# A change to a kernel

A Trainium2 kernel in Tile. Each change is traced through the code before it is run; then its result is given, and at the end why.

## The inputs

From the reference program:

~~~python
D_MODEL = 2048
BATCH = 1
SEQ = 512
DEPTH = 1
CHUNK = 64
Q_BLOCK = 128
HEAD_DIM = 64
D_MIX = D_MODEL
N_GROUPS = 4
GROUP_W = D_MIX // N_GROUPS
SB_HEADS = GROUP_W // HEAD_DIM
SB_WINDOW = 1024
DIFF_HEADS = GROUP_W // (2 * HEAD_DIM)
DIFF_WINDOW = 1024
LRU_BLOCKS = 8
LRU_BW = GROUP_W // LRU_BLOCKS
LRU_C = 8.0
LRU_CONV = 4
SC_CONV = 3
D_FF = 2 * D_MODEL
FFN_CONV = 3
N_BUCKETS = 32
MAX_DISTANCE = 128
N_IN_BLOCKS = 11
IN_COLS = N_IN_BLOCKS * GROUP_W
NORM_EPS = 1e-6
NEG_INF = -1e30
kernel_name = "hybrid_parallel_group_stream_encoder"
_drawn_inputs = setup_inputs
def setup_inputs(seed: int = 0) -> dict:
    key = jax.random.key(seed)
    ks = jax.random.split(key, 17)
    f32 = jnp.float32
    nrm = lambda k, s: jax.random.normal(k, s, dtype=f32)
    u = jax.random.uniform(ks[11], (DEPTH, GROUP_W), dtype=f32, minval=0.9, maxval=0.999)
    a0 = u ** (1.0 / LRU_C)
    return {
        "x": nrm(ks[0], (BATCH, SEQ, D_MODEL)),
        "norm_gains": 1.0 + 0.01 * nrm(ks[1], (DEPTH, 4, D_MODEL)),
        "w_in": nrm(ks[2], (DEPTH, D_MODEL, IN_COLS)) * D_MODEL ** -0.5,
        "w_out": nrm(ks[3], (DEPTH, D_MIX, D_MODEL)) * D_MIX ** -0.5,
        "rel_bias": 0.5 * nrm(ks[4], (N_BUCKETS, DIFF_HEADS)),
        "diff_lambda": 0.1 * nrm(ks[5], (DEPTH, 4, HEAD_DIM)),
        "diff_subln_g": 1.0 + 0.01 * nrm(ks[6], (DEPTH, 2 * HEAD_DIM)),
        "lru_conv_w": nrm(ks[7], (DEPTH, LRU_CONV, GROUP_W)) * LRU_CONV ** -0.5,
        "lru_conv_b": 0.01 * nrm(ks[8], (DEPTH, GROUP_W)),
        "lru_w_gate": nrm(ks[9], (DEPTH, 2, LRU_BLOCKS, LRU_BW, LRU_BW)) * LRU_BW ** -0.5,
        "lru_b_gate": 0.01 * nrm(ks[10], (DEPTH, 2, GROUP_W)),
        "lru_lambda": jnp.log(a0) - jnp.log1p(-a0),
        "sc_conv_w": nrm(ks[12], (DEPTH, SC_CONV, GROUP_W)) * SC_CONV ** -0.5,
        "ffn_w_up": nrm(ks[13], (DEPTH, D_MODEL, 2 * D_FF)) * D_MODEL ** -0.5,
        "ffn_conv_w": nrm(ks[14], (DEPTH, FFN_CONV, 2 * D_FF)) * FFN_CONV ** -0.5,
        "ffn_w_down": nrm(ks[15], (DEPTH, D_FF, D_MODEL)) * D_FF ** -0.5,
    }
def setup_inputs(seed=0):
    import zlib
    import numpy as np
    out = dict(_drawn_inputs(seed))
    spreads = {}
    factors = {'norm_gains': 3.023,
     'diff_subln_g': 64.0,
     'lru_conv_b': 15.893,
     'lru_b_gate': 64.0,
     'diff_lambda': 2.903}
    for name, (base, spread) in spreads.items():
        noise = np.random.default_rng([zlib.crc32(name.encode()), seed]).standard_normal(out[name].shape)
        drawn = base * np.exp(spread * noise) if base else spread * noise
        out[name] = __import__('jax').numpy.asarray(drawn.astype(out[name].dtype))
    for name, factor in factors.items():
        out[name] = (out[name] * factor).astype(out[name].dtype)
    return out
~~~

## The kernel

This version passes the check below.

~~~python
from contextlib import ExitStack
import numpy as np
import concourse.bass as bass
import concourse.tile as tile
from concourse import mybir
from concourse._compat import with_exitstack
F32 = mybir.dt.float32
F32R = mybir.dt.float32r
AF = mybir.ActivationFunctionType
ALU = mybir.AluOpType
PSUM = bass.MemoryType.PSUM
DRAM = bass.MemoryType.DRAM
P = 128
S = 512
D = 2048
KT = D // P
FF = 2 * D
EPS = 1e-6
AHEAD = 1000000
ALL = slice(0, S)
HALVES = (slice(0, S // 2), slice(S // 2, S))
NEG = -1e30
LAM_INIT = 0.8 - 0.6
PC = {}
_n = 0
for _name, _w in (("g", 64), ("lru_w", 16), ("lru_b", 4), ("b_gate", 8), ("lam", 4), ("sc_w", 12),
                  ("ffn_w", 192), ("sub_g", 1), ("dl", 256), ("rel", 4)):
    PC[_name] = _n
    _n += _w
NPAR = _n
CI, CT, C1, CJ, CH = 0, 128, 256, 384, 512
NCON = CH + 640
KB = {0: (0, 512), 1: (512, 384), 3: (896, 128), 2: (1024, 256)}
BANKS = ((0, 512, (0,)), (512, 512, (1, 3)), (1024, 256, (2,)))
@with_exitstack
def trunk(ctx: ExitStack, tc: tile.TileContext, xT, params, consts, wgate, w_in, w_out, w_up, w_dn, out):
    nc = tc.nc
    V, A, G, T = nc.vector, nc.scalar, nc.gpsimd, nc.tensor
    ctx.enter_context(tc.manual_schedule(engines={mybir.EngineType.PE}))
    const = ctx.enter_context(tc.tile_pool(name="const", bufs=1))
    act = ctx.enter_context(tc.tile_pool(name="act", bufs=1))
    wp = ctx.enter_context(tc.tile_pool(name="wp", bufs=3))
    big = ctx.enter_context(tc.tile_pool(name="big", bufs=16))
    dram = ctx.enter_context(tc.tile_pool(name="dram", bufs=1, space=DRAM))
    mm = ctx.enter_context(tc.tile_pool(name="mm", bufs=4, space=PSUM))
    pa = ctx.enter_context(tc.tile_pool(name="pa", bufs=4, space=PSUM))
    def mm_tile():
        return mm.tile([P, S], F32, name="mm")
    def pa_tile():
        return pa.tile([P, S], F32, name="pa")
    par = const.tile([P, NPAR], F32, name="par")
    with tc.high_priority(offset=AHEAD):
        nc.sync.dma_start(out=par[:, 0:64], in_=params[:, 0:64])
    con = const.tile([P, CH], F32, name="con")
    eps = const.tile([P, 1], F32, name="eps")
    V.memset(eps, EPS)
    ident = con[:, CI:CI + P]
    ones = con[:, C1:C1 + P]
    flip = con[:, CJ:CJ + P]
    def pc(name, i=0):
        return par[:, PC[name] + i:PC[name] + i + 1]
    def gain(i, k):
        return pc("g", i * KT + k)
    A.preload_act_table_set("natural_log_exp_and_others")
    def chunk(src, pieces=1):
        with tc.high_priority(offset=AHEAD):
            raw = wp.tile([P, 2, S], F32, name="w_raw")
            hi = wp.tile([P, 2, S], F32R, name="w_hi")
            lo = wp.tile([P, 2, S], F32R, name="w_lo")
            for i in range(pieces):
                sl = slice(2 * i // pieces, 2 * (i + 1) // pieces)
                nc.sync.dma_start(out=raw[:, sl], in_=src[:, sl])
                A.copy(out=hi[:, sl], in_=raw[:, sl])
                V.tensor_tensor(out=lo[:, sl], in0=raw[:, sl], in1=hi[:, sl].bitcast(F32), op=ALU.subtract)
        return hi, lo
    beside = {}
    clock = [0]
    def at(block, fn):
        assert block >= clock[0], (block, clock[0])
        beside.setdefault(block, []).append(fn)
    def tick():
        clock[0] += 1
        for fn in beside.pop(clock[0], ()):
            fn()
    def flush():
        while beside:
            tick()
    def matmul3(ps, sh, sl, mh, ml, first, last):
        T.matmul(ps, lhsT=sh, rhs=mh, start=first, stop=False)
        T.matmul(ps, lhsT=sh, rhs=ml, start=False, stop=False)
        T.matmul(ps, lhsT=sl, rhs=mh, start=False, stop=last)
    def group(chunks, hi, lo, order, evac, pool_tile=mm_tile, ts=ALL, before=None, tokens_out=False):
        n = len(chunks)
        w = ts.stop - ts.start
        pss = [pool_tile()[:, 0:w] for _ in range(4)]
        for c in range(n):
            if before is not None:
                before(c)
            fine = before is not None and c == 0
            wh, wl = chunk(chunks[c], 2 if fine else 1)
            for u, kk in ([(u, kk) for kk in range(2) for u in range(4)] if fine else
                          [(u, kk) for u in range(4) for kk in range(2)]):
                us = slice(u * P, (u + 1) * P)
                k = order[2 * c + kk]
                first, last = c == 0 and kk == 0, c == n - 1 and kk == 1
                if tokens_out:
                    matmul3(pss[u], hi[k][:, us], lo[k][:, us], wh[:, kk], wl[:, kk], first, last)
                else:
                    matmul3(pss[u], wh[:, kk, us], wl[:, kk, us], hi[k][:, ts], lo[k][:, ts], first, last)
                if last:
                    with tc.high_priority(offset=AHEAD):
                        more = evac(u, pss[u])
                    if more is not None:
                        more()
                if kk == 1:
                    tick()
    def split(src, hi, lo, scale=None):
        if scale is None:
            A.copy(out=hi, in_=src)
            V.tensor_tensor(out=lo, in0=src, in1=hi.bitcast(F32), op=ALU.subtract)
        else:
            A.activation(out=hi, in_=src, func=AF.Copy, scale=scale)
            V.scalar_tensor_tensor(out=lo, in0=src, scalar=scale, in1=hi.bitcast(F32),
                                   op0=ALU.mult, op1=ALU.subtract)
    def rstd_of(ss, n, dst, tmp):
        w = dst.shape[-1]
        v = tmp()[:, 0:w]
        V.tensor_scalar(out=v, in0=ss, scalar1=1.0 / n, scalar2=EPS, op0=ALU.mult, op1=ALU.add)
        y = tmp()[:, 0:w]
        A.activation(out=y, in_=ss, func=AF.Ln, scale=1.0 / n, bias=eps)
        A.activation(out=y, in_=y, func=AF.Exp, scale=-0.5)
        V.tensor_tensor(out=v, in0=v, in1=y, op=ALU.mult)
        V.tensor_tensor(out=v, in0=v, in1=y, op=ALU.mult)
        V.tensor_scalar(out=v, in0=v, scalar1=-0.5, scalar2=1.5, op0=ALU.mult, op1=ALU.add)
        V.tensor_tensor(out=dst, in0=v, in1=y, op=ALU.mult)
    held_back = []
    def traced():
        return len(nc.cur_bb.bb.instructions)
    def after_act(mark):
        held_back[:] = [i for i in list(nc.cur_bb.bb.instructions)[mark:] if type(i).__name__ == "InstActivation"]
    def order_act(ins):
        for i in held_back:
            if i.name != ins.ins.name:
                tc.add_manual_dep(ins.ins, i.name, mybir.DependencyInfo(
                    mybir.DependencyClass.NoSync, mybir.DependencyReason.DATA), reason="table sets")
        return ins
    act_h = [act.tile([P, S], F32R, name=f"ah{k}") for k in range(KT)]
    act_l = [act.tile([P, S], F32R, name=f"al{k}") for k in range(KT)]
    natural = list(range(KT))
    y_d = [dram.tile([P, S], F32, name=f"y_d{k}") for k in range(KT)]
    x1_d = [dram.tile([P, 4, S], F32, name=f"x1_d{q}") for q in range(4)]
    f_d = dram.tile([4, 640], F32, name="f_d")
    with ExitStack() as ph:
        t2p = ph.enter_context(tc.tile_pool(name="t2p", bufs=8))
        t5p = ph.enter_context(tc.tile_pool(name="t5p", bufs=6))
        ph1 = ph.enter_context(tc.tile_pool(name="ph1", bufs=1))
        sm = ph.enter_context(tc.tile_pool(name="sm", bufs=4))
        def t2(dt=F32):
            return t2p.tile([P, S], dt, name="t2")
        def t515():
            return t2p.tile([P, 515], F32, name="t515", bufs=2)
        def t5(dt=F32):
            return t5p.tile([P, 1280], dt, name="t5")
        def big_tile(dt=F32):
            return big.tile([P, S], dt, name="big")
        ssum = ph1.tile([P, S], F32, name="ssum")
        def load_x(c):
            with tc.high_priority(offset=AHEAD):
                xr = t5()[:, 0:2 * S].rearrange("p (k t) -> p k t", k=2)
                if c > 0:
                    nc.sync.dma_start(out=xr, in_=xT[2 * c:2 * c + 2].rearrange("k p t -> p k t"))
                for kk in range(2):
                    k = 2 * c + kk
                    if c == 0:
                        nc.sync.dma_start(out=xr[:, kk], in_=xT[k])
                    split(xr[:, kk], act_h[k], act_l[k], gain(0, k))
                for kk in range(2):
                    sq = t2()
                    A.activation(out=sq, in_=xr[:, kk], func=AF.Square)
                    if c + kk == 0:
                        G.tensor_copy(out=ssum, in_=sq)
                    else:
                        G.tensor_tensor(out=ssum, in0=ssum, in1=sq, op=ALU.add)
        wg = ph1.tile([P, 8, P], F32, name="wg")
        tri_r = const.tile([P, P], F32R, name="tri_r")
        ones_r = const.tile([P, P], F32R, name="ones_r")
        rstd0 = ph1.tile([P, S], F32, name="rstd0")
        rstd0q = ph1.tile([P, S], F32, name="rstd0q")
        rcol = ph1.tile([P, 4], F32, name="rcol")
        def load_consts():
            nc.sync.dma_start(out=par[:, 64:NPAR], in_=params[:, 64:NPAR])
            nc.sync.dma_start(out=con, in_=consts[:, 0:CH])
            nc.sync.dma_start(out=wg, in_=wgate)
            A.copy(out=tri_r, in_=con[:, CT:CT + P])
            A.copy(out=ones_r, in_=ones)
        def norm0():
            ps = pa_tile()
            T.matmul(ps, lhsT=ones, rhs=ssum, start=True, stop=True)
            with tc.high_priority(offset=AHEAD):
                rstd_of(ps, D, rstd0, t2)
            V.tensor_scalar(out=rstd0q, in0=rstd0, scalar1=0.125, scalar2=0.0, op0=ALU.mult, op1=ALU.add)
        def norm0_columns():
            ps = pa_tile()
            for tb in range(4):
                T.matmul(ps[:, tb:tb + 1], lhsT=rstd0[:, tb * P:(tb + 1) * P], rhs=ident[:, 0:1],
                         start=True, stop=True)
            V.tensor_copy(out=rcol, in_=ps[:, 0:4])
        def first(c):
            for n in ((0, 1) if c == 0 else (c + 1,) if c < 7 else ()):
                load_x(n)
            if c == 2:
                load_consts()
        at(25, norm0)
        at(50, norm0_columns)
        def in_group(g, evac, order=natural, **kw):
            group([w_in[g, c] for c in range(8)], act_h, act_l, order, evac, **kw)
        def mul_rstd(dst, ps, r=None):
            V.tensor_tensor(out=dst, in0=ps, in1=rstd0 if r is None else r, op=ALU.mult)
        def store_y(k, y):
            nc.sync.dma_start(out=y_d[k], in_=y)
        def lru_group(pair, before=None):
            xs, gs = {}, {}
            def evac(u, ps):
                b = 2 * pair + u // 2
                if u % 2 == 0:
                    xs[b] = t515()
                    V.memset(xs[b][:, 0:3], 0.0)
                    mul_rstd(xs[b][:, 3:515], ps)
                else:
                    gs[b] = big_tile()
                    mul_rstd(gs[b], ps)
            in_group(pair, evac, before=before)
            return xs, gs
        lru0 = lru_group(0, first)
        negb = ph1.tile([P, 8], F32, name="negb")
        V.tensor_scalar(out=negb, in0=par[:, PC["b_gate"]:PC["b_gate"] + 8], scalar1=-1.0, scalar2=0.0,
                        op0=ALU.mult, op1=ALU.add)
        lam_ap = par[:, PC["lam"]:PC["lam"] + 4]
        sp8 = ph1.tile([P, 4], F32, name="sp8")
        nsp8 = ph1.tile([P, 4], F32, name="nsp8")
        la_e = ph1.tile([P, 4], F32, name="la_e")
        la_s = ph1.tile([P, 4], F32, name="la_s")
        la_q = ph1.tile([P, 4], F32, name="la_q")
        la_m = ph1.tile([P, 4], F32, name="la_m")
        V.scalar_tensor_tensor(out=la_e, in0=lam_ap, scalar=-1.0, in1=lam_ap, op0=ALU.mult, op1=ALU.max)
        A.activation(out=la_e, in_=la_e, func=AF.Exp, scale=-1.0)
        V.tensor_scalar(out=la_s, in0=la_e, scalar1=2.0, scalar2=0.0, op0=ALU.add, op1=ALU.add)
        V.reciprocal(out=la_s, in_=la_s)
        V.tensor_tensor(out=la_s, in0=la_s, in1=la_e, op=ALU.mult)
        V.tensor_tensor(out=la_q, in0=la_s, in1=la_s, op=ALU.mult)
        V.memset(la_m, 1.0 / 17)
        for n in (15, 13, 11, 9, 7, 5, 3, 1):
            V.tensor_tensor(out=la_m, in0=la_m, in1=la_q, op=ALU.mult)
            V.tensor_scalar(out=la_m, in0=la_m, scalar1=1.0 / n, scalar2=0.0, op0=ALU.add, op1=ALU.add)
        V.tensor_tensor(out=la_m, in0=la_m, in1=la_s, op=ALU.mult)
        V.tensor_scalar(out=la_e, in0=lam_ap, scalar1=-1.0, scalar2=0.0, op0=ALU.mult, op1=ALU.max)
        V.scalar_tensor_tensor(out=sp8, in0=la_m, scalar=2.0, in1=la_e, op0=ALU.mult, op1=ALU.add)
        V.tensor_scalar(out=sp8, in0=sp8, scalar1=8.0, scalar2=0.0, op0=ALU.mult, op1=ALU.add)
        V.tensor_scalar(out=nsp8, in0=sp8, scalar1=-1.0, scalar2=0.0, op0=ALU.mult, op1=ALU.add)
        lm = ph1.tile([P, 2], F32, name="lm")
        lmp = ph1.tile([P, 128], F32, name="lmp")
        dl = PC["dl"]
        for i in range(2):
            V.tensor_tensor(out=lmp[:, i * 64:(i + 1) * 64], in0=par[:, dl + 128 * i:dl + 128 * i + 64],
                            in1=par[:, dl + 128 * i + 64:dl + 128 * i + 128], op=ALU.mult)
            V.reduce_sum(out=lm[:, i:i + 1], in_=lmp[:, i * 64:(i + 1) * 64], axis=mybir.AxisListType.X)
        A.activation(out=lm, in_=lm, func=AF.Exp)
        lam = ph1.tile([P, 1], F32, name="lam")
        V.scalar_tensor_tensor(out=lam, in0=lm[:, 0:1], scalar=LAM_INIT, in1=lm[:, 1:2],
                               op0=ALU.add, op1=ALU.subtract)
        gsub = ph1.tile([P, 1], F32, name="gsub")
        V.tensor_scalar(out=gsub, in0=pc("sub_g"), scalar1=1.0 - LAM_INIT, scalar2=0.0,
                        op0=ALU.mult, op1=ALU.add)
        def lru(pair, xs, gs):
            t0 = clock[0]
            mark = traced()
            keep = {}
            blocks = (2 * pair, 2 * pair + 1)
            def conv():
                for b in blocks:
                    order_act(A.activation(out=gs[b], in_=gs[b], func=AF.Gelu_apprx_tanh))
                after_act(mark)
                for b in blocks:
                    xb = xs[b]
                    xc = t2()
                    V.tensor_scalar(out=xc, in0=xb[:, 0:512], scalar1=pc("lru_w", 4 * b), scalar2=pc("lru_b", b),
                                    op0=ALU.mult, op1=ALU.add)
                    for j in range(1, 4):
                        V.scalar_tensor_tensor(out=xc, in0=xb[:, j:j + 512], scalar=pc("lru_w", 4 * b + j), in1=xc,
                                               op0=ALU.mult, op1=ALU.add)
                    keep[b] = xc
            def gates(b):
                xc = keep[b]
                sig = []
                for gi in range(2):
                    ps = pa_tile()
                    T.matmul(ps, lhsT=wg[:, gi * 4 + b, :], rhs=xc, start=True, stop=True)
                    e = big_tile()
                    order_act(A.activation(out=e, in_=ps, func=AF.Exp, scale=-1.0,
                                           bias=negb[:, gi * 4 + b:gi * 4 + b + 1]))
                    V.tensor_scalar(out=e, in0=e, scalar1=1.0, scalar2=0.0, op0=ALU.add, op1=ALU.add)
                    V.reciprocal(out=e, in_=e)
                    sig.append(e)
                a = big_tile()
                A.activation(out=a, in_=sig[0], func=AF.Exp, scale=nsp8[:, b:b + 1])
                th = sig[0]
                A.activation(out=th, in_=sig[0], func=AF.Tanh, scale=sp8[:, b:b + 1])
                V.tensor_tensor(out=xc, in0=xc, in1=sig[1], op=ALU.mult)
                a2 = sig[1]
                V.tensor_tensor(out=a2, in0=a, in1=a, op=ALU.mult)
                V.scalar_tensor_tensor(out=a2, in0=a2, scalar=1.0, in1=th, op0=ALU.add, op1=ALU.mult)
                keep[b] = (a, a2, xc)
            def scan():
                after_act(mark)
                for b in blocks:
                    a, a2, xc = keep[b]
                    order_act(A.activation(out=a2, in_=a2, func=AF.Sqrt))
                    V.tensor_tensor(out=xc, in0=xc, in1=a2, op=ALU.mult)
                    V.tensor_tensor_scan(out=a, data0=a, data1=xc, initial=0.0, op0=ALU.mult, op1=ALU.add)
                    y = t2()
                    V.tensor_tensor(out=y, in0=a, in1=gs[b], op=ALU.mult)
                    store_y(8 + b, y)
                after_act(mark)
            at(t0 + 1, conv)
            at(t0 + 9, lambda: gates(blocks[0]))
            at(t0 + 13, lambda: gates(blocks[1]))
            at(t0 + 22, scan)
        lru(0, *lru0)
        lru(1, *lru_group(1))
        TT = [ph1.tile([P, S], F32, name=f"TT{h}") for h in range(4)]
        def bias_values():
            onehot = t5()[0:32, 0:640]
            nc.sync.dma_start(out=onehot, in_=consts[0:32, CH:CH + 640])
            fb = t5()[0:4, 0:640]
            for c0, cw in ((0, 512), (512, 128)):
                ps = pa_tile()
                T.matmul(ps[0:4, 0:cw], lhsT=par[0:32, PC["rel"]:PC["rel"] + 4], rhs=onehot[:, c0:c0 + cw],
                         start=True, stop=True)
                V.tensor_copy(out=fb[:, c0:c0 + cw], in_=ps[0:4, 0:cw])
            nc.sync.dma_start(out=f_d, in_=fb)
        at(clock[0] + 26, bias_values)
        def qk_group(g, dst):
            def evac(u, ps):
                t = big_tile()
                mul_rstd(t, ps, rstd0q if u % 2 == 0 else rstd0)
                dst.setdefault(u // 2, []).append(t)
            in_group(g, evac)
        def v_group(g, dst):
            def evac(u, ps):
                t = big_tile()
                A.activation(out=t, in_=ps, func=AF.Copy, scale=rcol[:, u:u + 1])
                dst.append(t)
            in_group(g, evac, tokens_out=True)
        def stick(t0, pr, e, q, k, vs):
            rows = slice(64 * e, 64 * e + 64)
            h = 2 * pr + e
            st = {}
            def mask(t, kb):
                off = KB[kb][0]
                G.affine_select(out=t[:, off:off + P], in_=t[:, off:off + P], pattern=[[1, P]],
                                compare_op=ALU.is_gt, fill=0.0, base=0, channel_multiplier=-1)
            def logits(bank):
                c0, cw, kbs = BANKS[bank]
                if not st:
                    for n in ("na", "sp", "ls"):
                        st[n] = t5()
                    st["sh"], st["sl"] = t5(F32R), t5(F32R)
                na, sp, ls, sh, sl = (st[n] for n in ("na", "sp", "ls", "sh", "sl"))
                z = pa_tile()
                for kb in kbs:
                    off, w = KB[kb]
                    T.matmul(z[:, off - c0:off - c0 + w], lhsT=k[rows, kb * P:(kb + 1) * P],
                             rhs=q[rows, kb * P:512], start=kb == kbs[0], stop=kb == kbs[-1])
                cs = slice(c0, c0 + cw)
                with tc.issue_after(pre[0].ins):
                    A.activation(out=na[:, cs], in_=z[:, 0:cw], func=AF.Abs)
                    A.activation(out=na[:, cs], in_=na[:, cs], func=AF.Exp, scale=-1.0)
                    A.activation(out=na[:, cs], in_=na[:, cs], func=AF.Ln, bias=1.0)
                V.scalar_tensor_tensor(out=sp[:, cs], in0=z[:, 0:cw], scalar=0.0, in1=na[:, cs],
                                       op0=ALU.max, op1=ALU.add)
                for kb in kbs:
                    mask(sp, kb)
                V.scalar_tensor_tensor(out=ls[:, cs], in0=z[:, 0:cw], scalar=0.0, in1=na[:, cs],
                                       op0=ALU.min, op1=ALU.subtract)
                A.copy(out=sh[:, cs], in_=sp[:, cs])
                V.tensor_tensor(out=sl[:, cs], in0=sp[:, cs], in1=sh[:, cs].bitcast(F32), op=ALU.subtract)
            def sums(bank):
                c0, cw, kbs = BANKS[bank]
                cum = pa_tile()
                todo = []
                for kb in kbs:
                    off, w = KB[kb]
                    for part in (st["sh"], st["sl"]):
                        todo.append((off - c0, w, tri_r, part[:, off:off + w]))
                        for k2 in range(kb + 1, 4):
                            o2, w2 = KB[k2]
                            todo.append((off - c0 + w - w2, w2, ones_r, part[:, o2:o2 + w2]))
                for n, (o0, w, stat, mv) in enumerate(todo):
                    T.matmul(cum[:, o0:o0 + w], lhsT=stat, rhs=mv, start=n == 0, stop=n == len(todo) - 1)
                ls = st["ls"][:, c0:c0 + cw]
                V.tensor_tensor(out=ls, in0=ls, in1=cum[:, 0:cw], op=ALU.subtract)
                with tc.issue_after(pre[0].ins):
                    A.activation(out=ls, in_=ls, func=AF.Exp)
                for kb in kbs:
                    mask(st["ls"], kb)
            def values():
                o = pa_tile()
                for kb in range(4):
                    off, w = KB[kb]
                    T.matmul(o[rows, kb * P:512], lhsT=vs[kb][:, 64 * h:64 * h + 64],
                             rhs=st["ls"][:, off:off + w], start=kb == 0, stop=kb == 3)
                if e == 0:
                    ys[pr] = t2()
                A.copy(out=ys[pr][rows], in_=o[rows])
                if e == 1:
                    store_y(pr, ys.pop(pr))
            for n, bank in enumerate((1, 2, 0)):
                at(t0 + n, lambda bank=bank: logits(bank))
            for n, bank in enumerate((2, 1, 0)):
                at(t0 + 7 + n, lambda bank=bank: sums(bank))
            at(t0 + 13, values)
        pre = []
        def preload():
            pre.append(order_act(A.preload_act_table_set("natural_log_exp_and_others")))
        at(clock[0] + 26, preload)
        ys, vs = {}, []
        v_group(2, vs)
        t0 = 0
        for g, prs in ((3, (0, 1)), (4, (2, 3))):
            qk = {}
            qk_group(g, qk)
            t0 = max(t0, clock[0] + 2)
            for i, pr in enumerate(prs):
                for e in range(2):
                    stick(t0, pr, e, qk[i][0], qk[i][1], vs)
                    t0 += 12
        hks = {}
        def bias_load(h):
            hks[h] = t2()
            fv = f_d[h:h + 1, 0:1]
            nc.sync.dma_start(out=hks[h], in_=bass.AP(fv.tensor, fv.offset, [[1, P], [1, S]]))
        def bias_flip(h):
            ps = pa_tile()
            T.matmul(ps, lhsT=flip, rhs=hks.pop(h), start=True, stop=True)
            V.tensor_copy(out=TT[h], in_=ps)
            V.memset(TT[h][0:64, 448:512], NEG)
        def diff(t0, h, q, k, vd):
            st = {}
            def probs(i):
                w = P * (i + 1)
                p, rs = [], []
                for m in range(2):
                    rows = slice(64 * m, 64 * m + 64)
                    lg = pa_tile()
                    T.matmul(lg[:, 0:w], lhsT=q[rows, i * P:(i + 1) * P], rhs=k[rows, 0:w], start=True, stop=True)
                    pt = t2()
                    mx = sm.tile([P, 4], F32, name="mx")
                    V.tensor_tensor_reduce(out=pt[:, 0:w], in0=lg[:, 0:w], in1=TT[h][:, 512 - w:512], scale=1.0,
                                           scalar=-3.0e38, op0=ALU.add, op1=ALU.max, accum_out=mx[:, 0:1])
                    V.tensor_scalar(out=mx[:, 1:2], in0=mx[:, 0:1], scalar1=-1.0, scalar2=0.0,
                                    op0=ALU.mult, op1=ALU.add)
                    with tc.issue_after(pre[0].ins):
                        A.activation(out=pt[:, 0:w], in_=pt[:, 0:w], func=AF.Exp, bias=mx[:, 1:2],
                                     accum_out=mx[:, 2:3])
                    V.reciprocal(out=mx[:, 3:4], in_=mx[:, 2:3])
                    p.append(pt)
                    rs.append(mx)
                V.tensor_tensor(out=rs[1][:, 3:4], in0=rs[1][:, 3:4], in1=lam, op=ALU.mult)
                V.tensor_scalar(out=p[1][:, 0:w], in0=p[1][:, 0:w], scalar1=rs[1][:, 3:4], scalar2=0.0,
                                op0=ALU.mult, op1=ALU.add)
                V.scalar_tensor_tensor(out=p[0][:, 0:w], in0=p[0][:, 0:w], scalar=rs[0][:, 3:4], in1=p[1][:, 0:w],
                                       op0=ALU.mult, op1=ALU.subtract)
                st["p", i] = p[0]
            def flips(i):
                w = P * (i + 1)
                ps = pa_tile()
                for kb in range(i + 1):
                    T.transpose(out=ps[:, kb * P:(kb + 1) * P], in_=st["p", i][:, kb * P:(kb + 1) * P], identity=ident)
                st["at", i] = t2()
                A.copy(out=st["at", i][:, 0:w], in_=ps[:, 0:w])
            def values(i):
                if i == 0:
                    st["o"] = pa_tile()
                for kb in range(i + 1):
                    T.matmul(st["o"][:, i * P:(i + 1) * P], lhsT=vd[kb][:, h * P:(h + 1) * P],
                             rhs=st["at", i][:, kb * P:(kb + 1) * P], start=kb == 0, stop=kb == i)
                if i == 3:
                    st["ot"], st["sq"] = t2(), t2()
                    A.copy(out=st["ot"], in_=st["o"])
                    A.activation(out=st["sq"], in_=st["o"], func=AF.Square)
            def norm():
                ps = pa_tile()
                T.matmul(ps, lhsT=ones, rhs=st["sq"], start=True, stop=True)
                with tc.issue_after(pre[0].ins):
                    rstd_of(ps, P, st["sq"], t2)
                V.scalar_tensor_tensor(out=st["ot"], in0=st["ot"], scalar=gsub, in1=st["sq"],
                                       op0=ALU.mult, op1=ALU.mult)
                store_y(4 + h, st["ot"])
            for i in range(4):
                at(t0 + 7 * i, lambda i=i: probs(i))
                at(t0 + 7 * i + 8, lambda i=i: flips(i))
                at(t0 + 7 * i + 12, lambda i=i: values(i))
            at(t0 + 36, norm)
        for h in range(4):
            at(clock[0] + 4 + 2 * h, lambda h=h: bias_load(h))
            at(clock[0] + 14 + 2 * h, lambda h=h: bias_flip(h))
        vd = []
        v_group(5, vd)
        for g, hs in ((6, (0, 1)), (7, (2, 3))):
            qk = {}
            qk_group(g, qk)
            t0 = max(t0, clock[0] + 2)
            for i, h in enumerate(hs):
                diff(t0, h, qk[i][0], qk[i][1], vd)
                t0 += 28
        sc, y_sc = {}, {}
        def sc_done(b):
            cb, xb, bb = sc[("c", b)], sc[("x", b)], sc[("b", b)]
            V.tensor_tensor(out=cb[:, 3:515], in0=cb[:, 3:515], in1=xb, op=ALU.mult)
            t = t2()
            V.tensor_scalar(out=t, in0=cb[:, 1:513], scalar1=pc("sc_w", 3 * b), scalar2=0.0,
                            op0=ALU.mult, op1=ALU.add)
            for j in (1, 2):
                V.scalar_tensor_tensor(out=t, in0=cb[:, 1 + j:513 + j], scalar=pc("sc_w", 3 * b + j), in1=t,
                                       op0=ALU.mult, op1=ALU.add)
            V.tensor_tensor(out=bb, in0=t, in1=bb, op=ALU.mult)
            y_sc[12 + b] = bb
        for gi, units in enumerate(SC_ORDER):
            def evac(u, ps, units=units):
                kind, b = units[u]
                if kind == "c":
                    t = t515()
                    V.memset(t[:, 0:3], 0.0)
                    mul_rstd(t[:, 3:515], ps)
                else:
                    t = big_tile()
                    mul_rstd(t, ps)
                sc[(kind, b)] = t
            in_group(8 + gi, evac, Y_ORDER if gi == 2 else natural)
            done = [b for b in range(4) if all((kd, b) in sc for kd in "cxb")]
            for b in done:
                sc_done(b)
                for kd in "cxb":
                    sc.pop((kd, b))
        assert not beside
        with tc.high_priority(offset=AHEAD):
            for k in Y_ORDER:
                if k in y_sc:
                    yr = y_sc[k]
                elif k % 2 == 0:
                    pair = t5()
                    for kk in range(2):
                        nc.sync.dma_start(out=pair[:, kk * S:(kk + 1) * S], in_=y_d[k + kk])
                    yr = pair[:, 0:S]
                else:
                    yr = pair[:, S:2 * S]
                split(yr, act_h[k], act_l[k])
    with ExitStack() as ph:
        t2p = ph.enter_context(tc.tile_pool(name="t2f", bufs=8))
        ffp = ph.enter_context(tc.tile_pool(name="ffp", bufs=2))
        ph2 = ph.enter_context(tc.tile_pool(name="ph2", bufs=1))
        def t2(dt=F32):
            return t2p.tile([P, S], dt, name="f2")
        def t1(dt=F32):
            return t2p.tile([P, S // 2], dt, name="f1", bufs=3)
        class SumSq:
            def __init__(self, tag="q2", bufs=4, direct=1):
                self.n, self.tag, self.bufs, self.direct, self.last = 0, tag, bufs, direct, []
                self.acc = ph2.tile([P, S // 2], F32, name="ss", bufs=4)
            def add(self, src):
                sq = t2p.tile([P, S // 2], F32, name=self.tag, bufs=self.bufs)
                A.activation(out=sq, in_=src, func=AF.Square)
                if self.n == 0:
                    self.first = sq
                elif self.n < KT - self.direct:
                    G.tensor_tensor(out=self.acc, in0=self.first if self.n == 1 else self.acc, in1=sq, op=ALU.add)
                else:
                    self.last.append(sq)
                self.n += 1
                return self.n == KT
            def rstd(self, dst):
                ps = pa_tile()[:, 0:S // 2]
                terms = [self.acc] + self.last
                for n, t in enumerate(terms):
                    T.matmul(ps, lhsT=ones, rhs=t, start=n == 0, stop=n == len(terms) - 1)
                with tc.high_priority(offset=AHEAD):
                    rstd_of(ps, D, dst, t1)
        rstd1 = ph2.tile([P, S], F32, name="rstd1")
        rstd2 = ph2.tile([P, S], F32, name="rstd2")
        rstd3 = ph2.tile([P, S], F32, name="rstd3")
        ss1 = [SumSq("q1", 4), SumSq("q1", 4)]
        mg = {}
        xs = [ffp.tile([P, 4, S], F32, name="gh" if q % 2 == 0 else "gl") for q in range(4)]
        for q in range(4):
            nc.sync.dma_start(out=xs[q], in_=xT[4 * q:4 * q + 4].rearrange("k p t -> p k t"))
        def residual(hf):
            ts = HALVES[hf]
            ss1[hf].rstd(rstd1[:, ts])
            ss2 = SumSq()
            for k in range(KT):
                x1 = xs[k // 4][:, k % 4, ts]
                m = mg[k][:, ts]
                V.tensor_tensor(out=m, in0=m, in1=rstd1[:, ts], op=ALU.mult)
                V.tensor_tensor(out=x1, in0=x1, in1=m, op=ALU.add)
                split(x1, act_h[k][:, ts], act_l[k][:, ts], gain(2, k))
            for k in range(KT):
                ss2.add(xs[k // 4][:, k % 4, ts])
            at(clock[0] + 72, lambda: ss2.rstd(rstd2[:, ts]))
            if hf == 1:
                for q in range(4):
                    nc.sync.dma_start(out=x1_d[q], in_=xs[q])
        def out_group(g, hfs, ts, pool_tile):
            def evac(u, ps):
                k = 4 * g + u
                if k not in mg:
                    mg[k] = big.tile([P, S], F32, name="big")
                A.activation(out=mg[k][:, ts], in_=ps, func=AF.Copy, scale=gain(1, k))
                for hf in hfs:
                    if ss1[hf].add(ps if len(hfs) == 1 else ps[:, HALVES[hf]]):
                        at(clock[0] + 4, lambda: residual(hf))
            group([w_out[g, c] for c in range(8)], act_h, act_l, Y_ORDER, evac, pool_tile, ts)
        for g in range(2):
            out_group(g, (0, 1), ALL, mm_tile)
        for hf in range(2):
            for g in range(2, 4):
                out_group(g, (hf,), HALVES[hf], mm_tile if g == 2 else pa_tile)
        NJ = FF // S
        Gs = {}
        def up(j):
            ub, conv = {}, {}
            def evac(half, u, ps, ts):
                if ts.start == 0:
                    ub[half, u] = ffp.tile([P, 514], F32, name="ub", bufs=8)
                    V.memset(ub[half, u][:, 0:2], 0.0)
                t = ub[half, u]
                V.tensor_tensor(out=t[:, 2 + ts.start:2 + ts.stop], in0=ps, in1=rstd2[:, ts], op=ALU.mult)
                return (lambda: conv_glu(half, u)) if ts.stop == S else None
            def conv_glu(half, u):
                t = ub[half, u]
                ch = 3 * (half * 32 + 4 * j + u)
                y = t2()
                V.tensor_scalar(out=y, in0=t[:, 0:512], scalar1=pc("ffn_w", ch), scalar2=0.0,
                                op0=ALU.mult, op1=ALU.add)
                for i in (1, 2):
                    V.scalar_tensor_tensor(out=y, in0=t[:, i:i + 512], scalar=pc("ffn_w", ch + i), in1=y,
                                           op0=ALU.mult, op1=ALU.add)
                if half == 0:
                    mark = traced()
                    A.activation(out=y, in_=y, func=AF.Gelu_apprx_tanh)
                    after_act(mark)
                    conv[u] = y
                else:
                    V.tensor_tensor(out=y, in0=y, in1=conv[u], op=ALU.mult)
                    split(y, gh[:, u], gl[:, u])
            gh = ffp.tile([P, 4, S], F32R, name="gh")
            gl = ffp.tile([P, 4, S], F32R, name="gl")
            for ts in (HALVES if j == 0 else (ALL,)):
                for half in range(2):
                    group([w_up[8 * half + j, c] for c in range(8)], act_h, act_l, natural,
                          lambda u, ps, half=half, ts=ts: evac(half, u, ps, ts),
                          mm_tile if half == 0 else pa_tile, ts)
            Gs[j] = ([gh[:, i] for i in range(4)], [gl[:, i] for i in range(4)])
        acc = [None] * KT
        ss3 = [SumSq(), SumSq("q1", 4, 4)]
        def down_group(j, g, ts, hf=None):
            def evac(u, ps):
                k = 4 * g + u
                if j == 0:
                    acc[k] = big.tile([P, S], F32, name="big")
                    A.copy(out=acc[k], in_=ps)
                else:
                    V.tensor_tensor(out=acc[k][:, ts], in0=acc[k][:, ts], in1=ps, op=ALU.add)
                return (lambda: squares(hf, k)) if hf is not None else None
            def squares(hf, k):
                if ss3[hf].add(acc[k][:, ts]):
                    at(clock[0] + 4, lambda: finish(hf))
            gh, gl = Gs[j]
            group([w_dn[j, g, c] for c in range(2)], gh, gl, [0, 1, 2, 3], evac,
                  mm_tile if g % 2 == 0 else pa_tile, ts)
        def finish(hf):
            ts = HALVES[hf]
            ss3[hf].rstd(rstd3[:, ts])
            for k in range(KT):
                if k % 2 == 0:
                    o = t2().rearrange("p (k t) -> p k t", k=2)
                t = acc[k][:, ts]
                V.scalar_tensor_tensor(out=t, in0=t, scalar=gain(3, k), in1=rstd3[:, ts],
                                       op0=ALU.mult, op1=ALU.mult)
                (G if hf == 1 and k % 8 < 5 else V).tensor_tensor(out=o[:, k % 2], in0=t, in1=x1s[k][:, ts],
                                                                  op=ALU.add)
                if k % 2 == 1:
                    nc.sync.dma_start(out=out[hf, k // 2], in_=o)
        up(0)
        for j in range(NJ - 1):
            up(j + 1)
            for g in range(4):
                down_group(j, g, ALL)
        x1s = [act.tile([P, S], F32, name=f"ah{k}") for k in range(KT)]
        for k in range(KT):
            nc.sync.dma_start(out=x1s[k], in_=x1_d[k // 4][:, k % 4])
        order_act(A.preload_act_table_set("natural_log_exp_and_others"))
        for hf in range(2):
            for g in range(4):
                down_group(NJ - 1, g, HALVES[hf], hf)
        flush()
Y_ORDER = [8, 9, 10, 11, 0, 1, 2, 3, 4, 5, 6, 7, 12, 13, 14, 15]
SC_ORDER = (
    (("c", 0), ("x", 0), ("b", 0), ("c", 1)),
    (("x", 1), ("b", 1), ("c", 2), ("x", 2)),
    (("b", 2), ("c", 3), ("x", 3), ("b", 3)),
)
def _buckets():
    starts = [(-1200, 15), (-90, 14), (-63, 13), (-45, 12), (-31, 11), (-22, 10), (-15, 9), (-11, 8)]
    starts += [(-i, i) for i in range(7, 0, -1)] + [(0, 0)] + [(i, 16 + i) for i in range(1, 8)]
    starts += [(8, 24), (12, 25), (16, 26), (23, 27), (32, 28), (46, 29), (64, 30), (91, 31)]
    rel = np.arange(-511, 129)
    out = np.zeros(rel.shape, np.int64)
    for first, b in starts:
        out[rel >= first] = b
    return out
def _constants():
    c = np.zeros((P, NCON), np.float32)
    i = np.arange(P)
    c[i, CI + i] = 1.0
    c[:, CT:CT + P] = i[:, None] > i[None, :]
    c[:, C1:C1 + P] = 1.0
    c[i, CJ + P - 1 - i] = 1.0
    b = _buckets()
    c[b, CH + np.arange(640)] = 1.0
    return c
def _chunks(w, groups):
    k, n = w.shape
    w4 = w.reshape(k // 256, 2, P, n // P, P)
    return np.ascontiguousarray(
        np.stack([w4[:, :, :, list(g), :].transpose(0, 2, 1, 3, 4).reshape(k // 256, P, 2, 512) for g in groups]))
def _layout(x, norm_gains, w_in, w_out, rel_bias, diff_lambda, diff_subln_g, lru_conv_w, lru_conv_b,
            lru_w_gate, lru_b_gate, lru_lambda, sc_conv_w, ffn_w_up, ffn_conv_w, ffn_w_down):
    cols = lambda a: np.asarray(a).reshape(-1, P).T
    par = np.zeros((P, NPAR), np.float32)
    def put(name, a):
        par[:a.shape[0], PC[name]:PC[name] + a.shape[1]] = a
    put("g", np.concatenate([cols(norm_gains[0, i]) for i in range(4)], axis=1))
    taps = lambda w: w.T.reshape(-1, P, w.shape[0]).transpose(1, 0, 2).reshape(P, -1)
    put("lru_w", taps(lru_conv_w[0]))
    put("lru_b", cols(lru_conv_b[0]))
    put("b_gate", np.concatenate([cols(lru_b_gate[0, i]) for i in range(2)], axis=1))
    put("lam", cols(lru_lambda[0]))
    put("sc_w", taps(sc_conv_w[0]))
    put("ffn_w", taps(ffn_conv_w[0]))
    put("sub_g", diff_subln_g[0].reshape(P, 1))
    put("dl", np.broadcast_to(diff_lambda[0].reshape(1, 256), (P, 256)))
    put("rel", rel_bias)
    wg = np.zeros((P, 8, P), np.float32)
    for g in range(2):
        for n in range(8):
            r = 64 * (n % 2)
            wg[r:r + 64, g * 4 + n // 2, r:r + 64] = lru_w_gate[0, g, n]
    B = {n: 4 * i for i, n in enumerate(("sq", "sk", "sv", "dq", "dk", "dv", "lx", "lg", "b", "c", "x"))}
    two = lambda p, q, i: (B[p] + i, B[q] + i, B[p] + i + 1, B[q] + i + 1)
    four = lambda p: tuple(B[p] + i for i in range(4))
    groups = [two("lx", "lg", 0), two("lx", "lg", 2), four("sv"), two("sq", "sk", 0), two("sq", "sk", 2),
              four("dv"), two("dq", "dk", 0), two("dq", "dk", 2)]
    groups += [tuple(B[kd] + b for kd, b in u) for u in SC_ORDER]
    win = _chunks(w_in[0], groups)
    y_pairs = [k // 2 for k in Y_ORDER[::2]]
    win[10] = win[10][y_pairs]
    nat = lambda n: [tuple(range(4 * i, 4 * i + 4)) for i in range(n)]
    dn = _chunks(ffn_w_down[0], nat(4))
    return {
        "xT": np.ascontiguousarray(x[0].T).reshape(KT, P, S),
        "params": par,
        "consts": _constants(),
        "wgate": wg,
        "w_in": win,
        "w_out": np.ascontiguousarray(_chunks(w_out[0], nat(4))[:, y_pairs]),
        "w_up": _chunks(ffn_w_up[0], nat(16)),
        "w_dn": np.ascontiguousarray(dn.reshape(4, 8, 2, P, 2, 512).transpose(1, 0, 2, 3, 4, 5)),
    }
def kernel(**inputs):
    import concourse.bacc as bacc
    from concourse.bass_utils import run_bass_kernel_spmd
    named = _layout(**{k: np.asarray(v) for k, v in inputs.items()})
    nc = bacc.Bacc("TRN2", target_bir_lowering=False, num_devices=1, dynamic_dma_scratch_size=1024)
    arrays, args = {}, []
    for name, a in named.items():
        arrays[f"in_{name}_dram"] = a
        args.append(nc.dram_tensor(f"in_{name}_dram", a.shape, mybir.dt.from_np(a.dtype), kind="ExternalInput").ap())
    args.append(nc.dram_tensor("out_0_dram", (2, KT // 2, P, 2, S // 2), F32, kind="ExternalOutput").ap())
    with tile.TileContext(nc) as tc:
        trunk(tc, *args)
    r = run_bass_kernel_spmd(nc, [arrays], core_ids=[0])
    got = r.results[0]["out_0_dram"]
    return np.ascontiguousarray(got.transpose(0, 4, 1, 3, 2)).reshape(1, S, D)
~~~

## The check

Each version is built for the chip and then run in the instruction-level simulator with its race detector on. The run must end, and the outputs must be finite and agree with the reference within bounds. A version can fail by a data race, a semaphore race, a deadlock, NaN or inf, wrong values, a read of memory that it has not written, or a refusal by the build. The simulator fills memory that was never written with NaN and refuses most reads of bytes that still belong to an earlier tile. Tile gives a tile its slot at its first write; tiles of one tag take their slots in the order in which the code first writes them, while other ready work may be reordered; a deadlock over slots is found when the kernel is built.

## Change 1, to the kernel above

~~~diff
--- before.py
+++ after.py
@@ -28,7 +28,7 @@
     PC[_name] = _n
     _n += _w
 NPAR = _n
-CI, CT, C1, CJ, CH = 0, 128, 256, 384, 512
+CI, CT, C1, CH = 0, 128, 256, 384
 NCON = CH + 640
 KB = {0: (0, 512), 1: (512, 384), 3: (896, 128), 2: (1024, 256)}
 BANKS = ((0, 512, (0,)), (512, 512, (1, 3)), (1024, 256, (2,)))
@@ -56,7 +56,6 @@
     V.memset(eps, EPS)
     ident = con[:, CI:CI + P]
     ones = con[:, C1:C1 + P]
-    flip = con[:, CJ:CJ + P]
     def pc(name, i=0):
         return par[:, PC[name] + i:PC[name] + i + 1]
     def gain(i, k):
@@ -150,6 +149,7 @@
     y_d = [dram.tile([P, S], F32, name=f"y_d{k}") for k in range(KT)]
     x1_d = [dram.tile([P, 4, S], F32, name=f"x1_d{q}") for q in range(4)]
     f_d = dram.tile([4, 640], F32, name="f_d")
+    rows_d = [dram.tile([P, 640], F32, name=f"rows_d{h}") for h in range(4)]
     with ExitStack() as ph:
         t2p = ph.enter_context(tc.tile_pool(name="t2p", bufs=8))
         t5p = ph.enter_context(tc.tile_pool(name="t5p", bufs=6))
@@ -327,7 +327,7 @@
             at(t0 + 22, scan)
         lru(0, *lru0)
         lru(1, *lru_group(1))
-        TT = [ph1.tile([P, S], F32, name=f"TT{h}") for h in range(4)]
+        TT = {}
         def bias_values():
             onehot = t5()[0:32, 0:640]
             nc.sync.dma_start(out=onehot, in_=consts[0:32, CH:CH + 640])
@@ -338,20 +338,57 @@
                          start=True, stop=True)
                 V.tensor_copy(out=fb[:, c0:c0 + cw], in_=ps[0:4, 0:cw])
             nc.sync.dma_start(out=f_d, in_=fb)
+        def bias_rows(h):
+            nc.sync.dma_start(out=rows_d[h], in_=f_d[h:h + 1].broadcast_to([P, 640]))
+        def bias_load(h):
+            TT[h] = ph1.tile([P, S], F32, name="TT0") if h == 0 else value_tile("vs")
+            fv = rows_d[h][0:1, P - 1:P]
+            nc.sync.dma_start(out=TT[h], in_=bass.AP(fv.tensor, fv.offset, [[639, P], [1, S]]))
+            V.memset(TT[h][0:64, 448:512], NEG)
         at(clock[0] + 26, bias_values)
+        LOW, HIGH = slice(0, 64), slice(64, 128)
+        class Scores:
+            def query(self, ps):
+                f = t2()
+                mul_rstd(f, ps, rstd0q)
+                return lambda: self.split_query(f)
+            def split_query(self, f):
+                self.qs = [big_tile(F32R) for _ in range(2)]
+                for t, own, other in zip(self.qs, (LOW, HIGH), (HIGH, LOW)):
+                    A.copy(out=t[own], in_=f[own])
+                    V.tensor_tensor(out=t[other], in0=f[own], in1=t[own].bitcast(F32), op=ALU.subtract)
+            def key(self, ps):
+                f = t2()
+                mul_rstd(f, ps)
+                return lambda: self.split_key(f)
+            def split_key(self, f):
+                self.kh = [big_tile(F32R) for _ in range(2)]
+                self.kl = big_tile(F32R)
+                for t, own, other in zip(self.kh, (LOW, HIGH), (HIGH, LOW)):
+                    A.copy(out=t[own], in_=f[own])
+                    A.copy(out=t[other], in_=f[own])
+                    V.tensor_tensor(out=self.kl[own], in0=f[own], in1=t[own].bitcast(F32), op=ALU.subtract)
+            def transposed(self, z, e, ks, ts, first, last):
+                own = (LOW, HIGH)[e]
+                T.matmul(z, lhsT=self.kh[e][:, ks], rhs=self.qs[e][:, ts], start=first, stop=False)
+                T.matmul(z, lhsT=self.kl[own, ks], rhs=self.qs[e][own, ts], start=False, stop=last)
+            def straight(self, z, e, ts, ks):
+                own = (LOW, HIGH)[e]
+                T.matmul(z, lhsT=self.qs[e][:, ts], rhs=self.kh[e][:, ks], start=True, stop=False)
+                T.matmul(z, lhsT=self.qs[e][own, ts], rhs=self.kl[own, ks], start=False, stop=True)
         def qk_group(g, dst):
             def evac(u, ps):
-                t = big_tile()
-                mul_rstd(t, ps, rstd0q if u % 2 == 0 else rstd0)
-                dst.setdefault(u // 2, []).append(t)
+                return (dst[u // 2].query if u % 2 == 0 else dst[u // 2].key)(ps)
             in_group(g, evac)
-        def v_group(g, dst):
+        def value_tile(tag):
+            return ph1.tile([P, S], F32, name=tag, bufs=4)
+        def v_group(g, dst, tag):
             def evac(u, ps):
-                t = big_tile()
+                t = value_tile(tag)
                 A.activation(out=t, in_=ps, func=AF.Copy, scale=rcol[:, u:u + 1])
                 dst.append(t)
             in_group(g, evac, tokens_out=True)
-        def stick(t0, pr, e, q, k, vs):
+        def stick(t0, pr, e, qk, vs):
             rows = slice(64 * e, 64 * e + 64)
             h = 2 * pr + e
             st = {}
@@ -369,8 +406,8 @@
                 z = pa_tile()
                 for kb in kbs:
                     off, w = KB[kb]
-                    T.matmul(z[:, off - c0:off - c0 + w], lhsT=k[rows, kb * P:(kb + 1) * P],
-                             rhs=q[rows, kb * P:512], start=kb == kbs[0], stop=kb == kbs[-1])
+                    qk.transposed(z[:, off - c0:off - c0 + w], e, slice(kb * P, (kb + 1) * P), slice(kb * P, 512),
+                                  kb == kbs[0], kb == kbs[-1])
                 cs = slice(c0, c0 + cw)
                 with tc.issue_after(pre[0].ins):
                     A.activation(out=na[:, cs], in_=z[:, 0:cw], func=AF.Abs)
@@ -424,35 +461,24 @@
             pre.append(order_act(A.preload_act_table_set("natural_log_exp_and_others")))
         at(clock[0] + 26, preload)
         ys, vs = {}, []
-        v_group(2, vs)
+        v_group(2, vs, "vs")
         t0 = 0
         for g, prs in ((3, (0, 1)), (4, (2, 3))):
-            qk = {}
+            qk = (Scores(), Scores())
             qk_group(g, qk)
             t0 = max(t0, clock[0] + 2)
             for i, pr in enumerate(prs):
                 for e in range(2):
-                    stick(t0, pr, e, qk[i][0], qk[i][1], vs)
+                    stick(t0, pr, e, qk[i], vs)
                     t0 += 12
-        hks = {}
-        def bias_load(h):
-            hks[h] = t2()
-            fv = f_d[h:h + 1, 0:1]
-            nc.sync.dma_start(out=hks[h], in_=bass.AP(fv.tensor, fv.offset, [[1, P], [1, S]]))
-        def bias_flip(h):
-            ps = pa_tile()
-            T.matmul(ps, lhsT=flip, rhs=hks.pop(h), start=True, stop=True)
-            V.tensor_copy(out=TT[h], in_=ps)
-            V.memset(TT[h][0:64, 448:512], NEG)
-        def diff(t0, h, q, k, vd):
+        def diff(t0, h, qk, vd):
             st = {}
             def probs(i):
                 w = P * (i + 1)
                 p, rs = [], []
                 for m in range(2):
-                    rows = slice(64 * m, 64 * m + 64)
                     lg = pa_tile()
-                    T.matmul(lg[:, 0:w], lhsT=q[rows, i * P:(i + 1) * P], rhs=k[rows, 0:w], start=True, stop=True)
+                    qk.straight(lg[:, 0:w], m, slice(i * P, (i + 1) * P), slice(0, w))
                     pt = t2()
                     mx = sm.tile([P, 4], F32, name="mx")
                     V.tensor_tensor_reduce(out=pt[:, 0:w], in0=lg[:, 0:w], in1=TT[h][:, 512 - w:512], scale=1.0,
@@ -502,16 +528,18 @@
                 at(t0 + 7 * i + 12, lambda i=i: values(i))
             at(t0 + 36, norm)
         for h in range(4):
-            at(clock[0] + 4 + 2 * h, lambda h=h: bias_load(h))
-            at(clock[0] + 14 + 2 * h, lambda h=h: bias_flip(h))
+            at(clock[0] + 4 + 2 * h, lambda h=h: bias_rows(h))
+        at(clock[0] + 20, lambda: bias_load(0))
+        for h in range(1, 4):
+            at(t0 + 4 + 2 * h, lambda h=h: bias_load(h))
         vd = []
-        v_group(5, vd)
+        v_group(5, vd, "vd")
         for g, hs in ((6, (0, 1)), (7, (2, 3))):
-            qk = {}
+            qk = (Scores(), Scores())
             qk_group(g, qk)
             t0 = max(t0, clock[0] + 2)
             for i, h in enumerate(hs):
-                diff(t0, h, qk[i][0], qk[i][1], vd)
+                diff(t0, h, qk[i], vd)
                 t0 += 28
         sc, y_sc = {}, {}
         def sc_done(b):
@@ -724,7 +752,6 @@
     c[i, CI + i] = 1.0
     c[:, CT:CT + P] = i[:, None] > i[None, :]
     c[:, C1:C1 + P] = 1.0
-    c[i, CJ + P - 1 - i] = 1.0
     b = _buckets()
     c[b, CH + np.arange(640)] = 1.0
     return c
~~~

### Trace

1. The diff in order:
- Offsets: `CJ` goes, `CH` 512 to 384, `con` 384 columns, `flip` gone.
- `rows_d`: four DRAM tiles [128, 640].
- `TT` becomes a dict; `bias_rows` is new and `bias_load` gets another body; `bias_flip` and its matmul go.
- `Scores`: ten `big` F32R tiles per qk group, plus `t2` tiles `f`.
- `value_tile`: ph1 tags "vs" and "vd", four slots each; V tiles leave `big`; TT[1..3] take "vs".
- `stick` and `diff` take logits from `transposed` and `straight`.
- The `at` calls for the bias move; `_constants` loses the flip matrix.

2. Constants. CI=0, CT=128, C1=256, CH=384, NCON=1024. `con` loads columns 0..383; onehot loads `consts[0:32, CH:CH+640]`, columns 384..1023, where `c[b, CH + np.arange(640)]` put them. No use of `flip` or `CJ` remains. Closed.

3. Bias values. `rows_d[h]` holds f[h] in each of 128 rows. `bias_load` starts at flat 127 with `[[639, P], [1, S]]`: element (p, s) is 127 + 639p + s = 640p + (127 − p + s), so row p, column 127 − p + s. For p=0: columns 127..638; p=64: 63..574; p=127: 0..511. The largest flat index is 127+81153+511 = 81791, below 81920. The old path loaded f[p+s] and flipped p to 127−p, giving f[127−p+s]. The two agree, and the memset mask is kept.

4. Order of the bias chain. `fb` to `f_d` is traced at tick 64+26 = 90. Let X = 128 be the tick after group 3; group 4 ends at X+32. `bias_rows` runs at X+36..X+42, `bias_load(0)` at X+52. Each read names the tensor the prior DMA wrote, through the same `bass.AP(fv.tensor, ...)` form, so Tile has a RAW to wait on. The Trainium skill's DMA page says that such a pair needs the first DMA's completion wait, and that a source may repeat; the step-0 source of `broadcast_to` is a source. `TT[0]` is first read by probs at X+98. Ordered.

5. Are the "vs" slots free for TT[1..3]? After the stick loop t0: group 3 gives X+2, +14, +26, +38, leaving X+50; group 4 gives X+50, 62, 74, 86, leaving X+98. The last `values` runs at X+86+13 = X+99. The loads sit at t0+4+2h with that t0 = X+98: X+104, X+106, X+108. All vs readers are traced before. Heads 1, 2, 3 first read TT at X+126, X+154, X+182. No cycle, since the waited matmuls precede in PE's fixed order.

6. Can `big` (16 slots) deadlock? Each `Scores` holds 2+2+1 = 5. Group 3 evacuates near X: 10 live. Pair 0 is last read at X+14+2 = X+16, pair 1 at X+40. Group 4 evacuates at X+29..X+32: 5 live plus 10 new = 15. Group 4's logits end at X+88; group 6 evacuates at X+93..X+96 with 10. Head 0 probs end X+119; group 7 at X+125..128: head 1's 5 plus 10 = 15. Group 8, X+160: 10 plus x0, b0 = 12. Group 9, X+192: head 2 ended at X+175, so 5 + b0 + x1, b1, x2 = 9. Group 10 adds b2, x3, b3 after some release. Never above 16, and each release hangs on PE work earlier in the code. The last event is norm of head 3 at X+182+36 = X+218, before X+224, so `assert not beside` holds.

7. `t2`, eight slots. `f` adds up to four short tiles per qk group. At X+125..128 the others live are at(2), p0(3), at(3) and head 1's pair: five. The f tiles need A and V work on a resident tile to be freed, and that work needs `big` slots, which step 6 counts, so a wait here ends. `mul_rstd` on f frees the mm bank first. Closed.

8. Space. const: 2244+1536+4+512+512, padded about 4864. act 65536, wp 36864, big 32768: 140032. Phase 1 adds t2 16384, t515 4160, t5 30720, the large ph1 tiles 10240, small ones about 864, TT0 2048, vs and vd 16384, sm 128: about 220960. Phase 2 before the change: 140544 + 87296 (f2 16384, f1 3072, squares 8192, gh/gl 32768, ub 16640, rstd 6144, ss 4096) = 227840, and it built. Phase 1 lies below that.

9. Score arithmetic. For e=0, qs[0] low = round(q), high = q − round(q); kh[0] holds round(k) in both halves. The K=128 product is qh·kh + ql·kh; `kl[own]` with `qs[e][own]` adds qh·kl. Only ql·kl is dropped. For e=1 own is HIGH and all halves swap alike. `kl` is written low on the first trip and high on the second, so all its 128 partitions are written. Groups order sq, sk, sq, sk: u=0,1 go to dst[0], u=2,3 to dst[1].

10. Accumulation in one bank. Bank 1, kbs (1,3): kb=1's first matmul has start, its second adds; kb=3's first finds cleared bits and overwrites columns 384..511, its second adds and stops. The columns of kb=1 and kb=3 are disjoint. `straight` starts and stops per tile. Does K=64 after K=128 put different row tiles in one bank? The Trainium skill's PSUM page warns about row tiles that run concurrently. Here all K=64 writes into one `z` or `lg` tile come from one `e` and take the same `own` rows, and the K=128 ones cover all rows; no two use disjoint rows. Closed.

11. Operand legality. V's subtract has two SBUF inputs, `f[own]` and `t[own]`, both starting at partition 0 or both at 64, as the VectorE page wants for quadrants; the output starts at the other half. ScalarE copies move 64 partitions between starts 0 and 64. Both start on quadrants; the Trainium skill states no bar on an output starting elsewhere. Matmul operands are all F32R on both sides, each written through an F32R output, and `kl[own]` and `qs[e][own]` share their start partition.

12. Weighing. No fault is found. The riskiest new access is TT[1..3] in the "vs" slots, closed by `at(t0 + 4 + 2 * h, ...)` after the last `values`; next is `big` at 15 of 16. The residual doubt is the builder's view of the half-partition F32R matmul and the shifted outputs. The version is expected to pass.

Verdict before the run: it passes the check (chance of passing: 83 in 100).

### Result

The version passed the check.

## Why change 1 passed

A near version deadlocked:

~~~text
DeadlockException: Deadlock detected!
Tile t515_4222 (needed by I-4223, InstMemset from kernel.py::560) is waiting for a slot of tag 't515' (without tag= or offset=, a tile's tag is its name) of pool 't2p' (bufs=2); all of that tag's slots are held by t515_3766, t515_3799.
Tile v_2432 (needed by I-2433, InstActivation from kernel.py::379) is waiting for a slot of tag 'v' (without tag= or offset=, a tile's tag is its name) of pool 'ph1' (bufs=4); all of that tag's slots are held by v_1194, v_1202, v_1210, v_1218.
[cut]
~~~

From that version to this one (the hunks that bear on the fault; 4 others are left out):

~~~diff
--- before.py
+++ after.py
@@ -328,5 +328,5 @@
         lru(0, *lru0)
         lru(1, *lru_group(1))
-        TT = [ph1.tile([P, S], F32, name=f"TT{h}") for h in range(4)]
+        TT = {}
         def bias_values():
             onehot = t5()[0:32, 0:640]
@@ -339,4 +339,11 @@
                 V.tensor_copy(out=fb[:, c0:c0 + cw], in_=ps[0:4, 0:cw])
             nc.sync.dma_start(out=f_d, in_=fb)
+        def bias_rows(h):
+            nc.sync.dma_start(out=rows_d[h], in_=f_d[h:h + 1].broadcast_to([P, 640]))
+        def bias_load(h):
+            TT[h] = ph1.tile([P, S], F32, name="TT0") if h == 0 else value_tile("vs")
+            fv = rows_d[h][0:1, P - 1:P]
+            nc.sync.dma_start(out=TT[h], in_=bass.AP(fv.tensor, fv.offset, [[639, P], [1, S]]))
+            V.memset(TT[h][0:64, 448:512], NEG)
         at(clock[0] + 26, bias_values)
         LOW, HIGH = slice(0, 64), slice(64, 128)
@@ -374,7 +381,9 @@
                 return (dst[u // 2].query if u % 2 == 0 else dst[u // 2].key)(ps)
             in_group(g, evac)
-        def v_group(g, dst):
+        def value_tile(tag):
+            return ph1.tile([P, S], F32, name=tag, bufs=4)
+        def v_group(g, dst, tag):
             def evac(u, ps):
-                t = ph1.tile([P, S], F32, name="v", bufs=4)
+                t = value_tile(tag)
                 A.activation(out=t, in_=ps, func=AF.Copy, scale=rcol[:, u:u + 1])
                 dst.append(t)
@@ -453,5 +462,5 @@
         at(clock[0] + 26, preload)
         ys, vs = {}, []
-        v_group(2, vs)
+        v_group(2, vs, "vs")
         t0 = 0
         for g, prs in ((3, (0, 1)), (4, (2, 3))):
@@ -530,8 +529,10 @@
             at(t0 + 36, norm)
         for h in range(4):
-            at(clock[0] + 4 + 2 * h, lambda h=h: bias_load(h))
-            at(clock[0] + 14 + 2 * h, lambda h=h: bias_flip(h))
+            at(clock[0] + 4 + 2 * h, lambda h=h: bias_rows(h))
+        at(clock[0] + 20, lambda: bias_load(0))
+        for h in range(1, 4):
+            at(t0 + 4 + 2 * h, lambda h=h: bias_load(h))
         vd = []
-        v_group(5, vd)
+        v_group(5, vd, "vd")
         for g, hs in ((6, (0, 1)), (7, (2, 3))):
             qk = (Scores(), Scores())
@@ -752,5 +753,4 @@
     c[:, CT:CT + P] = i[:, None] > i[None, :]
     c[:, C1:C1 + P] = 1.0
-    c[i, CJ + P - 1 - i] = 1.0
     b = _buckets()
     c[b, CH + np.arange(640)] = 1.0
~~~

The easiest place to break is the lifetime of the four V tiles. With X = 128 as the tick after group 3, `v_group(5, ...)` evacuates around X+61 to X+64. The last stick `values` still reads `vs[kb]` at X+99.

The near version gave both V groups `name="v", bufs=4`. Its message shows that: `v_2432`, needed by an InstActivation, waits while `v_1194`, `v_1202`, `v_1210` and `v_1218` hold every slot. Those four are likely the stick V tiles, released only by later `values` matmuls. PE order is fixed by `manual_schedule`. Likely group 6's matmuls, which need the mm banks that the blocked activations hold, stand ahead of those `values`; the printed message is cut before any PE line. The `t515_4222` line is likely a follow-on.

`value_tile(tag)` with `v_group(2, vs, "vs")` and `v_group(5, vd, "vd")` gives the second group its own four slots. The vs slots are then reused for TT[1..3] only at X+104 to X+108, after X+99; first use is X+126. Dropping three TT tiles, 6144 bytes, helps pay for the 8192 bytes of vd.

The deciding rule comes from the code and the message: a slot must not wait on PE work that stands, in the fixed PE order, behind work that needs the blocked instruction.

The trace in hindsight. The forecast was right. Step 5 decided most: it put the last stick `values` at X+99 and the TT loads at X+104 to X+108. The trace listed the tags "vs" and "vd" in step 1 but never tested the X+61 to X+64 evacuation against X+99, which is where the near version broke.

Step 7 is false in "the others live are at(2), p0(3), at(3) and head 1's pair: five": `values(2)` of head 0 last reads at(2) at X+124, and at most three other t2 tiles are live together in code order. Step 4 is false in "through the same `bass.AP(fv.tensor, ...)` form": `bias_rows` reads `f_d[h:h + 1].broadcast_to([P, 640])`, and only `bias_load` uses that form. Step 11's "the output starts at the other half" holds for `split_query` alone: in `split_key` the subtract writes `self.kl[own]`, the same half as its inputs.

The pass settles, for build and simulator, step 11's shifted outputs and step 12's half-partition F32R matmul. On a chip: not run.

To carry over. When two groups of tiles share a tag, or a tag is reused for another purpose, place the first write of the new tiles against the last traced read of the old ones, and check that no fixed-order PE work between them needs the blocked evacuation.
